# A change to a kernel

A Trainium2 kernel in raw Bass. Each change is traced through the code before it is run; then its result is given, and at the end why.

## The inputs

From the reference program:

~~~python
D_MODEL = 1024
BATCH = 1
SEQ = 256
DEPTH = 1
N_HEADS = 8
HEAD_DIM = 128
ATTN_WIDTH = N_HEADS * HEAD_DIM
ROPE_THETA = 10000.0
IDX_HEADS = 8
IDX_DIM = 64
IDX_TOPK_MAX = 256
Q_BLOCK = 32
SGU_GROUPS = 8
SGU_WIDTH = 1024
SGU_GROUP_DIM = SGU_WIDTH // SGU_GROUPS
CHUNK = 128
N_GROUPS = 4
EXPERTS_PER_GROUP = 8
N_EXPERTS = N_GROUPS * EXPERTS_PER_GROUP
TOP_K_INNER = 2
D_EXPERT = 256
NORM_EPS = 1e-6
SPLIT_SIZES = (ATTN_WIDTH, ATTN_WIDTH, ATTN_WIDTH,
               IDX_HEADS * IDX_DIM, IDX_DIM, IDX_HEADS,
               SGU_WIDTH, SGU_WIDTH,
               D_MODEL, D_MODEL)
D_IN_PROJ = sum(SPLIT_SIZES)
HEAD_DIM_2 = 64
A_HEADS = 4
B_HEADS = 4
C_HEADS = 8
C_KV_HEADS = 2
A_W = A_HEADS * HEAD_DIM_2
B_W = B_HEADS * HEAD_DIM_2
C_QW = C_HEADS * HEAD_DIM_2
C_KVW = C_KV_HEADS * HEAD_DIM_2
N_BRANCH = 3
IN_SIZES = (A_W, A_W, A_W, B_W, B_W, B_W, B_HEADS, C_QW, C_KVW, C_KVW, D_MODEL, D_MODEL, D_MODEL)
IN_COLS = sum(IN_SIZES)
MOBA_BLOCK = 256
def setup_inputs(seed=0):
    out = dict(first_inputs(seed))
    for name, value in second_inputs(seed + 1).items():
        if name != "x":
            out[name + "_2"] = value
    return out
def setup_inputs(seed=0):
    import zlib
    import numpy as np
    out = dict(_drawn_inputs(seed))
    spreads = {}
    factors = {'sgu_norm_g': 2.796,
     'b_router_group': 4.862,
     'b_router_expert': 3.831,
     'ln1_2': 2.712,
     'sinks_2': 5.041,
     'conv_b_2': 3.824,
     'ln2_2': 3.273}
    for name, (base, spread) in spreads.items():
        noise = np.random.default_rng([zlib.crc32(name.encode()), seed]).standard_normal(out[name].shape)
        drawn = base * np.exp(spread * noise) if base else spread * noise
        out[name] = __import__('jax').numpy.asarray(drawn.astype(out[name].dtype))
    for name, factor in factors.items():
        out[name] = (out[name] * factor).astype(out[name].dtype)
    return out
~~~

## The kernel

This version passes the check below. Parts that the changes do not touch are left out, as marked.

~~~python
import numpy as np
import concourse.bass as bass
from concourse import mybir
from contextlib import ExitStack
P = 128
S = 256
NT = S // P
D = 1024
KT = D // P
HEADS = 8
IDX_HEADS = 8
IDX_DIM = 64
# ... lines 13 to 15 left out
EXPERTS = 32
FE = 256
BANK = 512
UNIT = 512
STAGES = 2
QUAD = 4
TOPK_ROUNDS = SELECT // 8
POOL_SPLITS = (("pc", 0), ("wo2", 0))
CAP = P // QUAD
QUADS = EXPERTS // QUAD
# ... lines 26 to 64 left out
def schedule():
# ... lines 66 to 184 left out
    for n, u in enumerate(units):
# ... lines 186 to 189 left out
        u["size"] = {"kiwi": KT * P, "kvc": KT * 260}.get(u["name"], KT * UNIT)
# ... lines 191 to 195 left out
def two_blocks(nc, a, out):
# ... lines 197 to 202 left out
    with ctx:
        def sb(name, shape, dt=fp32):
            return ctx.enter_context(nc.sbuf_tensor(name, shape, dt))
        def sem(name):
            return ctx.enter_context(nc.semaphore(name))
# ... lines 208 to 214 left out
        stage = at_kib("stage", 0, [P, STAGES, KT * UNIT])
        w_hi = at_kib("w_hi", 32, [P, STAGES, KT * UNIT], r32)
        w_lo = at_kib("w_lo", 64, [P, STAGES, KT * UNIT], r32)
        moe_ring = at_kib("moe_ring", 0, [P, 3, 2 * KT * UNIT])
        up_odd = at_kib("up_odd", 136, [P, 2, KT // 2, UNIT])
        up_odd_c = at_kib("up_odd_c", 96, [P, KT // 2, UNIT])
        up_odd_d = at_kib("up_odd_d", 152, [P, KT // 2, UNIT])
        down_odd_a = at_kib("down_odd_a", 176, [P, 2, 2, D])
        down_odd_b = at_kib("down_odd_b", 104, [P, 2, 2, D])
        h_tok = at_kib("h_tok", 96, [P, NT, D])
# ... lines 225 to 232 left out
        v_tok = at_kib("v_tok", 136, [P, NT, D])
# ... lines 234 to 236 left out
        sv = at_kib("sv", 152, [P, NT * D])
        sv_tok = sv[:, :].rearrange("p (t d) -> p t d", t=NT)
        gate_sv = sv[:, :].rearrange("p (f t) -> p f t", t=S)
        down_hi = at_kib("down_hi", 152, [P, 2 * D], r32)
        gate_ga = at_kib("gate_ga", 160, [P, KT, S])
        sgu_bias = gate_ga[:, 4:8, :].rearrange("p f t -> p (f t)")
        down_lo = at_kib("down_lo", 160, [P, 2 * D], r32)
        down_hi9 = at_kib("down_hi9", 0, [P, 2 * D], r32)
        down_lo9 = at_kib("down_lo9", 8, [P, 2 * D], r32)
        y_tok = at_kib("y_tok", 104, [P, NT, D])
        y_junk = at_kib("y_junk", 112, [P, NT, D])
# ... lines 248 to 250 left out
        wide_g = at_kib("wide_g", 160, [P, D])
        choice = at_kib("choice", 192, [P, NT, D])
        router_rows = at_kib("router_rows", 164, [P, S])
        mreg = at_kib("mreg", 168, [P, NT * D])
# ... lines 255 to 257 left out
        rope_a = mreg[:, 0:2 * BANK].rearrange("p (b n) -> p b n", b=2)
        rope_b = mreg[:, 2 * BANK:4 * BANK].rearrange("p (b n) -> p b n", b=2)
# ... lines 260 to 264 left out
        sgu_raw = oreg[:, 0:D].rearrange("p (g s) -> p g s", g=8)
        sgu_wt = oreg[:, D:2 * D].rearrange("p (g t) -> p g t", g=8)
# ... lines 267 to 269 left out
        stage_b = at_kib("stage_b", 176, [P, KT * UNIT])
# ... lines 271 to 281 left out
        forget = [v_tok[:, 0, 640:D], v_tok[:, 1, 640:D], qk[:, 13 * S:13 * S + 384], qk[:, 13 * S + 384:16 * S]]
# ... lines 283 to 300 left out
        sgu_mv, sgu_st = cell(4), cell(24)
        logf, lf2, cum = cell(8), cell(8), cell(8)
        npass_i = cell(1).bitcast(i32)
        rows_a, rows_b = qk[:, 0:P], qk[0:88, P:2 * P]
        rel_lhs, bucket = qk[0:34, 2 * P:2 * P + 12], qk[0:34, 512:512 + SKEW]
        rel_row = qk[0:12, 1024:1024 + SKEW]
        pos_i = k_feat[:, 0, :].bitcast(i32)
        ang, turns = k_feat[:, 1:3, :], k_feat[:, 3:5, :]
        lg = choice[:, 0, 0:72].rearrange("p (t e) -> p t e", t=NT)
        g_cell = [choice[:, 0, 128 + 16 * n:136 + 16 * n].rearrange("p (t g) -> p t g", t=NT) for n in range(8)]
        e_cell = [choice[:, 1, 64 * n:64 * n + 64].rearrange("p (t e) -> p t e", t=NT) for n in range(10)]
        one_cell = [choice[:, 0, 320 + 2 * n:322 + 2 * n] for n in range(16)]
        pick = qk[:, 0:256].rearrange("p (t e c) -> p t e c", t=NT, e=QUAD)
        pick_gate = qk[:, 256:512].rearrange("p (t e c) -> p t e c", t=NT, e=QUAD)
        spread = qk[:, 512:768]
        xg = qk[:, 768:1792].rearrange("p (k c) -> p k c", k=KT)
        silu_g, act_tok = qk[:, 1792:2048], qk[:, 2048:2304]
        act_feat = qk[:, 2304:2560].rearrange("p (f c) -> p f c", f=2)
        y_slots = qk[:, 2560:3584]
        conv = qk[:, 0:2048].rearrange("p (b m t) -> p b m t", b=2, m=4)
        silu_ff = qk[:, 2048:3072].rearrange("p (b n) -> p b n", b=2)
        ps = ctx.enter_context(nc.psum_tensor("ps", [P, 8, BANK], fp32))
        bias_rows = nc.dram_tensor("bias_rows", [12, COPIES, SKEW], fp32).ap()
        loaded = [sem(f"loaded{n}") for n in range(STAGES)]
        hi_ready, lo_ready, pool_lo_ready = sem("hi_ready"), sem("lo_ready"), sem("pool_lo_ready")
        act_split, dve_split = sem("act_split"), sem("dve_split")
        router_in, router_done = sem("router_in"), sem("router_done")
        router_zero, rows_ready = sem("router_zero"), sem("rows_ready")
        gain_in, vec_in, tab_in, misc_in, pos_in = sem("gain_in"), sem("vec_in"), sem("tab_in"), sem("misc_in"), sem("pos_in")
        x_in = [sem(f"x_in{n}") for n in range(NT)]
        bias_out, bias_in, normf_in, lnf_in, out_done = sem("bias_out"), sem("bias_in"), sem("normf_in"), sem("lnf_in"), sem("out_done")
        pj_full, at_full = sem("pj_full"), sem("at_full")
        pj_free = [sem(f"pj_free{n}") for n in range(4)]
        at_free = [sem(f"at_free{n}") for n in range(4)]
        dve_done, act_done, pool_done = sem("dve_done"), sem("act_done"), sem("pool_done")
        consts_ready = sem("consts_ready")
        vec_ready = sem("vec_ready")
        relrow_ready = sem("relrow_ready")
        squares, pow_ready, xs_ready, norm_tr = sem("squares"), sem("pow_ready"), sem("xs_ready"), sem("norm_tr")
        xf_act, xf_dve = sem("xf_act"), sem("xf_dve")
        ang_ready, trig_ready = sem("ang_ready"), sem("trig_ready")
        rope_parts, rope_added = sem("rope_parts"), sem("rope_added")
        score_added, score_ready = sem("score_added"), sem("score_ready")
        causal_ready, picked, mask_ready = sem("causal_ready"), sem("picked"), sem("mask_ready")
        sgu_var, sgu_pow, sgu_normed = sem("sgu_var"), sem("sgu_pow"), sem("sgu_normed")
        sguw_masked, mixed = sem("sguw_masked"), sem("mixed")
        lmax_ready, exp_done, rinv_ready = sem("lmax_ready"), sem("exp_done"), sem("rinv_ready")
        p_normed, av_hi = sem("p_normed"), sem("av_hi")
        gated, pab_added, merged_ready, h_ready = sem("gated"), sem("pab_added"), sem("merged_ready"), sem("h_ready")
        router_exp, sel_ready, npass_ready = sem("router_exp"), sem("sel_ready"), sem("npass_ready")
        pos_updated = sem("pos_updated")
        moe_in = [sem(f"moe_in{n}") for n in range(5)]
        pick_ready, gate_pick_ready = sem("pick_ready"), sem("gate_pick_ready")
        gather_a, gather_b, spread_full, spread_ready = sem("gather_a"), sem("gather_b"), sem("spread_full"), sem("spread_ready")
        xg_a, xg_b, up_a, up_full = sem("xg_a"), sem("xg_b"), sem("up_a"), sem("up_full")
        silu_ready, act_ready, act_tr, actf_ready = sem("silu_ready"), sem("act_ready"), sem("act_tr"), sem("actf_ready")
        down_a, down_b, y_a, y_b, scattered = sem("down_a"), sem("down_b"), sem("y_a"), sem("y_b"), sem("scattered")
        scaled, squares_g, ms_ready, rstd_ready = sem("scaled"), sem("squares_g"), sem("ms_ready"), sem("rstd_ready")
        logf_ready, exp_f, ln_f, forget_ready, cum_ready = sem("logf_ready"), sem("exp_f"), sem("ln_f"), sem("forget_ready"), sem("cum_ready")
        esink_ready = sem("esink_ready")
        ff_up_in, ff_down_in = [sem(f"ff_up_in{n}") for n in range(2)], [sem(f"ff_down_in{n}") for n in range(2)]
        ff_hi, ff_lo, ffd_hi, ffd_lo = sem("ff_hi"), sem("ff_lo"), sem("ffd_hi"), sem("ffd_lo")
        ff_act_hi, ff_act_lo = sem("ff_act_hi"), sem("ff_act_lo")
        ff_up, ff_tap, ff_half, ff_conv, ff_silu, ff_act, ff_down = sem("ff_up"), sem("ff_tap"), sem("ff_half"), sem("ff_conv"), sem("ff_silu"), sem("ff_act"), sem("ff_down")
        ff_down0 = sem("ff_down0")
        y_ready = [sem(f"y_ready{n}") for n in range(NT)]
        block = ctx.enter_context(nc.Block())
        class Chain:
            def __init__(self, eng, done):
                self.eng, self.done, self.n = eng, done, 0
            def step(self, ins):
                self.n += 1
                ins.then_inc(self.done, 1)
                self.eng.wait_ge(self.done, self.n)
        def pj_wait_free(eng, n):
            if n >= 4:
                eng.wait_ge(pj_free[n % 4], n // 4)
        def at_wait_free(eng, n):
            if n >= 4:
                eng.wait_ge(at_free[n % 4], n // 4)
        def wait_read(eng, op, kind, i):
            n = where[kind, i]
            for b in range(4):
                if n >= b:
                    eng.wait_ge((pj_free if op == "pj" else at_free)[b], (n - b) // 4 + 1)
        def norm_bank(i, b):
            at = next(n for n, s in enumerate(steps) if s["op"] == "norm" and s["i"] == i)
            after = next(s for s in steps[at:] if s["op"] in ("pj", "ffn"))
            return (after.get("n", 0) + b) % 4
        def wait_split(eng, n, half=1):
            done = [s for s in steps if s["op"] == "split" and (s["unit"], s["half"]) <= (n, half)]
            pool = sum(s["pool"] for s in done)
            first = 2 if n > 0 else half + 1
            eng.wait_ge(lo_ready, first + len(done) - pool)
            if pool:
                eng.wait_ge(pool_lo_ready, pool)
        def col(tensor, base, u):
            if isinstance(u, int):
                return tensor[:, base + 2 * u:base + 2 * u + 1]
            return tensor[:, bass.ds(u * 2 + base, 1)]
        def staged(n):
            return stage[:, units[n]["stage"], :]
        def staged3(n, cols=UNIT):
            return staged(n)[:, 0:KT * cols].rearrange("p (k c) -> p k c", c=cols)
        def parts(n, cols=UNIT):
            return [w[:, n % STAGES, 0:KT * UNIT // cols * cols].rearrange("p (k c) -> p k c", c=cols) for w in (w_hi, w_lo)]
        def ff_stage(p):
            return stage_b[:, :] if p == 0 else stage[:, 0, :]
        def ff_down_pair(u):
            if not isinstance(u, int) or u < FFN_UNITS - 2:
                return down_hi[:, :], down_lo[:, :]
            if u == FFN_UNITS - 2:
                return down_hi9[:, :], down_lo9[:, :]
            return w_hi[:, 0, 0:2 * D], w_lo[:, 0, 0:2 * D]
        def ff_down_stage(p):
            return stage[:, 1, 2 * D * p:2 * D * (p + 1)]
        def head2(h):
            if h < HEADS_A:
                return "a", h // 2, 2 + h // 2, h % 2, h * HD2, h
            if h < HEADS_A + HEADS_B:
                b = h - HEADS_A
                return "b", 4 + b // 2, 6 + b // 2, b % 2, 256 + b * HD2, b
            c = h - HEADS_A - HEADS_B
# ... lines 424 to 434 stand in the diff
        def out2(h):
            kind, qt, _, half, _, _ = head2(h)
            return slice(half * HD2, half * HD2 + HD2), {"a": qt, "b": qt - 2, "c": qt - 4}[kind]
        @block.sync
        def _(eng):
            w_in = a["w_in"][0].rearrange("(k p) n -> p k n", p=P)
            w_in2 = a["w_in_2"][0].rearrange("(k p) n -> p k n", p=P)
            wa = a["w_branch_a"][0].rearrange("(k p) n -> p k n", p=P)
            wb = a["w_branch_b"][0].rearrange("(k p) n -> p k n", p=P)
            wo = a["w_out"][0].rearrange("(k p) n -> p k n", p=P)
            wo2 = a["w_o_2"][0].rearrange("(k p) n -> p k n", p=P)
            first = {"qi": QI0, "q": Q0, "k": K0, "v": V0, "su": SU0, "sv": SV0, "ga": GA0, "gb": GB0}
            def load(n):
                u = units[n]
                name, i, full = u["name"], u["i"], loaded[u["stage"]]
                if name == "kiwi":
                    eng.dma_start(staged3(n, P), w_in[:, :, KI0:KI0 + P]).then_inc(full, 16)
                elif name in first:
                    c = first[name] + i * UNIT
                    eng.dma_start(staged3(n), w_in[:, :, c:c + UNIT]).then_inc(full, 16)
                elif name in ("wa", "wb", "wo", "wo2"):
                    w = {"wa": wa, "wb": wb, "wo": wo, "wo2": wo2}[name]
                    eng.dma_start(staged3(n), w[:, :, i * UNIT:(i + 1) * UNIT]).then_inc(full, 16)
                elif name == "kvc":
                    dst = staged3(n, 260)
                    eng.dma_start(dst[:, :, 0:256], w_in2[:, :, KC0:KC0 + 256]).then_inc(full, 16)
                    eng.dma_start(dst[:, :, 256:260], w_in2[:, :, FB0:FB0 + 4]).then_inc(full, 16)
                elif name in ("qka", "vaqb", "kbvb"):
                    c = {"qka": 0, "vaqb": 512, "kbvb": 1024}[name]
                    eng.dma_start(staged3(n), w_in2[:, :, c:c + UNIT]).then_inc(full, 16)
                elif name == "qc":
                    dst = staged(n).rearrange("p (k i j c) -> p k i j c", k=KT, j=2, c=HD2)
                    src = w_in2[:, :, QC0:QC0 + UNIT].rearrange("p k (j i c) -> p k j i c", j=2, c=HD2)
                    for j in range(2):
                        for k in range(KT):
                            eng.dma_start(dst[:, k, :, j, :], src[:, k, j, :, :]).then_inc(full, 16)
                elif name == "g2":
                    c = GATE0 + i * UNIT
                    eng.dma_start(staged3(n), w_in2[:, :, c:c + UNIT]).then_inc(full, 16)
                elif name == "pab":
                    dst = staged(n).rearrange("p (k c) -> p k c", c=D)
                    eng.dma_start(dst[:, 0:2, :], a["w_pa_2"][0].rearrange("(k p) n -> p k n", p=P)).then_inc(full, 16)
                    eng.dma_start(dst[:, 2:4, :], a["w_pb_2"][0].rearrange("(k p) n -> p k n", p=P)).then_inc(full, 16)
                elif name == "pc":
                    dst = staged(n).rearrange("p (k c) -> p k c", c=D)
                    src = a["w_pc_2"][0].rearrange("(j k p) n -> j p k n", j=2, p=HD2)
                    for j in range(2):
                        eng.dma_start(dst[j * HD2:(j + 1) * HD2, :, :], src[j]).then_inc(full, 16)
            x_view = a["x"][0].rearrange("(t p) d -> p t d", p=P)
            for t in range(NT):
                eng.dma_start(h_tok[:, t, :], x_view[:, t, :]).then_inc(x_in[t], 16)
            eng.dma_start(rows_a[0:8], a["norm1_g"][0].rearrange("(f p) -> f p", p=P)).then_inc(gain_in, 16)
            def small_loads():
                rows = [(rows_a[8:16], a["sgu_norm_g"][0]), (rows_a[24:32], a["ln1_2"][0]),
                        (rows_a[32:40], a["ln2_2"][0]), (rows_a[40:84], a["conv_b_2"][0]), (rows_a[84:128], a["conv_w_2"][0, 0])]
                for dst, src in rows:
                    eng.dma_start(dst, src.rearrange("(f p) -> f p", p=P)).then_inc(vec_in, 16)
                for s in range(2):
                    eng.dma_start(rows_a[16 + 4 * s:20 + 4 * s], a["norm2_g"][0, s * BANK:(s + 1) * BANK].rearrange("(p k) -> k p", k=4),
                                  allow_slow_non_contiguous=True).then_inc(vec_in, 16)
                eng.dma_start(rows_b, a["conv_w_2"][0, 1:3].rearrange("w (f p) -> (w f) p", p=P)).then_inc(vec_in, 16)
                eng.dma_start(rel_lhs[0:32], a["rel_bias_2"]).then_inc(tab_in, 16)
                eng.dma_start(rel_lhs[32:34], a["c_masked"]).then_inc(tab_in, 16)
                eng.dma_start(bucket, a["c_bucket"]).then_inc(tab_in, 16)
                eng.dma_start(sgu_raw, a["sgu_w"][0].rearrange("g t s -> t g s")).then_inc(misc_in, 16)
                eng.dma_start(sgu_bias, a["sgu_b"][0].rearrange("g t -> (g t)").unsqueeze(0).broadcast_to([P, D])).then_inc(misc_in, 16)
                eng.dma_start(b_router[:, 0:GROUPS], a["b_router_group"].broadcast_to([P, GROUPS])).then_inc(misc_in, 16)
                eng.dma_start(b_router[:, GROUPS:], a["b_router_expert"].broadcast_to([P, EXPERTS])).then_inc(misc_in, 16)
                eng.dma_start(b_f, a["b_f_2"].broadcast_to([P, HEADS_B])).then_inc(misc_in, 16)
                eng.dma_start(sinks, a["sinks_2"].broadcast_to([P, HEADS_C])).then_inc(misc_in, 16)
# ... lines 505 to 531 stand in the diff
                if n >= STAGES:
                    wait_split(eng, n - STAGES)
                load(n)
                if n == units_one - 2:
                    eng.wait_ge(pj_full, where["wa", 3] + 1)
                    load_up(1, 1, 0, low)
                    load_down(1, 1, low)
            assert units_one % STAGES == 0 and STAGES == 2
            wait_split(eng, units_one - 2)
            load_up(0, 0, 0, low)
            eng.wait_ge(merged_ready, 4)
            eng.wait_ge(router_zero, 1)
            for s in range(2):
                k = slice(4 * s, 4 * s + 4)
                eng.dma_start(w_router[:, k, 0:GROUPS],
                              a["w_router_group"][0].rearrange("(s p k) n -> s p k n", s=2, p=P)[s]).then_inc(router_in, 16)
                eng.dma_start(w_router[:, k, GROUPS:GROUPS + EXPERTS],
                              a["w_router_expert"][0].rearrange("(s p k) n -> s p k n", s=2, p=P)[s]).then_inc(router_in, 16)
            wait_split(eng, units_one - 1)
            load_up(0, 0, 0, high)
            eng.wait_ge(pj_full, units[units_one - 2]["read"])
            load_up(0, 0, 1, low)
            load_down(0, 0, low)
            eng.wait_ge(pj_full, units[units_one - 1]["read"])
            load_up(0, 0, 1, high)
            load_down(0, 0, high)
            eng.wait_ge(norm_tr, 8)
            load_up(1, 1, 0, range(2, 3))
            eng.wait_ge(pj_full, where["router", 0] + 1)
            load_up(1, 1, 0, range(3, 4))
            load_down(1, 1, high)
            load_rest(0)
            eng.wait_ge(npass_ready, 1)
            passes = eng.value_load(npass_i[0:1, 0:1], min_val=1, max_val=S // CAP)
            with eng.If(passes > 1):
                with eng.Fori(1, passes) as r:
# ... lines 568 to 578 stand in the diff
                    eng.wait_ge(bias_out, 16)
                    eng.wait_ge(down_b, passes * QUADS)
                    for p in range(0, P, COPIES):
                        skewed = bass.AP(bias_rows.tensor, P - 1 - p, [[SKEW - 1, COPIES], [COPIES * SKEW, 12], [1, S]])
                        eng.dma_start(bias2[p:p + COPIES], skewed).then_inc(bias_in, 16)
                if n < units_one + STAGES:
                    eng.wait_ge(up_a, passes * QUADS)
                else:
                    wait_split(eng, n - STAGES)
                load(n)
            w_up2 = a["w_up_2"][0].rearrange("(k p) (b n) -> b p k n", p=P, b=2)
            w_down2 = a["w_down_2"][0].rearrange("(f p) n -> p f n", p=P)
            def load_ff(u, p):
                static = isinstance(u, int)
                if not static or u >= 2:
                    eng.wait_ge(ff_lo, u * 2 - 2)
                cols = slice(u * 256, u * 256 + 256) if static else bass.ds(u * 256, 256)
                for b in range(2):
                    dst = ff_stage(p).rearrange("p (k b c) -> p k b c", k=KT, b=2)[:, :, b, :]
                    eng.dma_start(dst, w_up2[b][:, :, cols]).then_inc(ff_up_in[p], 16)
                if not static or u >= 2:
                    eng.wait_ge(ffd_lo, u - 1)
                rows = slice(2 * u, 2 * u + 2) if static else bass.ds(u * 2, 2)
                eng.dma_start(ff_down_stage(p).rearrange("p (m c) -> p m c", m=2), w_down2[:, rows, :]).then_inc(ff_down_in[p], 16)
            assert len(units) % 2 == 1
            eng.wait_ge(dve_split, 12)
            wait_split(eng, len(units) - 2)
            load_ff(0, 0)
            wait_split(eng, len(units) - 1)
            load_ff(1, 1)
            eng.wait_ge(h_ready, 8)
            eng.dma_start(wide_g2, a["ln_f_2"].unsqueeze(0).broadcast_to([P, D])).then_inc(lnf_in, 16)
            with eng.Fori(1, FFN_UNITS // 2) as i:
                load_ff(i * 2, 0)
                load_ff(i * 2 + 1, 1)
            load_ff(FFN_UNITS - 1, 0)
            eng.wait_ge(y_ready[0], 1)
            eng.dma_start(out[0].rearrange("(t p) d -> p t d", p=P)[:, 0, :], y_tok[:, 0, :]).then_inc(out_done, 16)
            eng.wait_ge(out_done, 16 * NT)
        @block.tensor
        def _(eng):
            mm = eng.matmul
            eng.wait_ge(consts_ready, 3)
            def three(out, still, moving, first, last):
                mm(out, still[0], moving[0], start=first, stop=False)
                mm(out, still[0], moving[1], start=False, stop=False)
                return mm(out, still[1], moving[0], start=False, stop=last)
            coming = []
            def wait_coming(k):
                while coming and coming[0][0] <= k:
# ... lines 629 to 641 left out
            def fill_pj(s):
# ... lines 643 to 654 left out
                if s["unit"] is not None:
                    w = parts(s["unit"], {"kiwi": P, "kvc": 260, "pab": D, "pc": D}.get(kind, UNIT))
# ... lines 657 to 676 left out
                elif kind in ("v", "sv"):
                    last = by_tokens(bank, 0, BANK, i % 2, w, 0)
# ... lines 679 to 688 left out
                elif kind in ("wo", "wo2"):
                    last = by_tokens(bank, 0, BANK, i % 2, w, 0)
# ... lines 691 to 760 left out
                elif kind == "pt":
                    eng.wait_ge(p_normed, i + 1)
                    for c in range(3):
                        last = eng.transpose(ps[:, bank, c * P:(c + 1) * P], lp[:, i % 2, c * P:(c + 1) * P], ident[:, :])
                elif kind == "av":
                    wait_read(eng, "at", "pt", i)
                    if i == 0:
                        wait_read(eng, "pj", "v", 3)
                    if i < HEADS:
                        o, v0, v1 = ps[:, bank, 0:S], v_tok[:, 0, i * P:(i + 1) * P], v_tok[:, 1, i * P:(i + 1) * P]
                    else:
                        _, _, _, half, c, _ = head2(i - HEADS)
                        o = ps[half * HD2:half * HD2 + HD2, bank, 0:S]
                        v0, v1 = v_tok[:, 0, c:c + HD2], v_tok[:, 1, c:c + HD2]
                    mm(o, v0, ptb[:, i % 2, 0:S], start=True, stop=False)
                    last = mm(o[:, P:S], v1, ptb[:, i % 2, S:384], start=False, stop=True)
                elif kind == "cum":
                    eng.wait_ge(logf_ready, 1)
                    lf = logf.rearrange("p (t h) -> p t h", t=NT)
                    for t in range(NT):
                        for j in range(t + 1):
                            last = mm(ps[:, bank, 4 * t:4 * t + 4], tri[:, (t - j) * P:(t - j + 1) * P], lf[:, j, :],
                                      start=(j == 0), stop=(j == t))
                elif kind == "cumrow":
                    lf = logf.rearrange("p (t h) -> p t h", t=NT)
                    mm(ps[:, bank, 0:S], lf[:, 0, i:i + 1].broadcast_to([P, P]), tri[:, :], start=True, stop=False)
                    last = mm(ps[:, bank, P:S], lf[:, 1, i:i + 1].broadcast_to([P, P]), tri[:, 0:P], start=False, stop=True)
                last.then_inc(at_full, 1)
            def residual_into_psum():
                for b in range(4):
                    fills = sum(1 for s in steps[:steps.index(cur)] if s["op"] == "at" and s["n"] % 4 == b)
                    eng.wait_ge(at_free[b], fills)
                before = sum(1 for s in steps[:steps.index(cur)] if s.get("kind") in ("wo", "wo2"))
                eng.wait_ge(h_ready, before)
                for t in range(NT):
                    for hf in range(2):
                        mm(ps[:, 4 + 2 * t + hf, :], ident[:, :], h_tok[:, t, hf * BANK:(hf + 1) * BANK],
                           start=True, stop=False, skip_group_check=True)
            def norm(i):
                for t in range(NT):
                    eng.wait_ge(xs_ready, NT * i + t + 1)
                    for k in range(KT):
                        bank, c = norm_bank(i, k // 2), (k % 2) * S + t * P
                        fills = sum(1 for s in steps[:steps.index(cur)] if s["op"] == "pj" and s["n"] % 4 == bank)
                        if t == 0 and k % 2 == 0 and fills:
                            eng.wait_ge(pj_free[bank], fills)
                        last = eng.transpose(ps[:, bank, c:c + P], xs_tok[:, t, k * P:(k + 1) * P], ident[:, :])
                        if t == NT - 1 and k % 2 == 1:
                            last.then_inc(norm_tr, 1)
                    if t == 0 and i in (1, 3):
# ... lines 811 to 817 stand in the diff
                for half in range(2):
                    for kk in range(4):
                        k = 4 * half + kk
                        for t in range(NT):
                            last = mm(ps[:, half, kk * P:(kk + 1) * P], xs_tok[:, t, k * P:(k + 1) * P],
                                      pick[:, t, :, :].rearrange("p e c -> p (e c)"), start=(t == 0), stop=(t == 1))
                    last.then_inc((gather_a, gather_b)[half], 1)
                eng.wait_ge(gate_pick_ready, it + 1)
                eng.wait_ge(actf_ready, it + 1)
                for t in range(NT):
                    last = eng.transpose(ps[:, 3, t * P:(t + 1) * P],
                                         pick_gate[:, t, :, :].rearrange("p e c -> p (e c)"), ident[:, :])
                last.then_inc(spread_full, 1)
                eng.wait_ge(act_ready, it + 1)
                for half in range(2):
                    eng.wait_ge((xg_a, xg_b)[half], it + 1)
                    if half == 0:
                        eng.wait_ge(moe_in[(0, 4)[p]], it * 32 + (64, 32)[p])
                    else:
                        eng.wait_ge(moe_in[1], it * 64 + 64)
                    for kk in range(4):
# ... lines 839 to 845 stand in the diff
                for f in range(2):
                    last = eng.transpose(ps[:, 3, S + f * P:S + (f + 1) * P], act_tok[:, f:2 * P:2], ident[:, :])
                last.then_inc(act_tr, 1)
                eng.wait_ge(actf_ready, it + 2)
                eng.wait_ge(moe_in[2 + p], (it - p) * (8 * QUAD) + 16 * QUAD)
                for half in range(2):
# ... lines 852 to 858 stand in the diff
                for half in range(2):
                    eng.wait_ge((y_a, y_b)[half], it + 2)
                    for t in range(NT):
                        last = mm(ps[:, 4 + 2 * t + half, :], spread[:, t * P:(t + 1) * P],
                                  y_slots[:, half * BANK:(half + 1) * BANK], start=False, stop=False,
                                  skip_group_check=True)
                last.then_inc(scattered, 1)
            def moe():
                for primed in (y_a, y_b, act_ready, actf_ready, spread_full, scattered):
                    eng.sem_inc(primed, 1)
# ... lines 869 to 877 stand in the diff
                def up(u, p):
                    eng.wait_ge(ff_lo, u * 2 + 2)
                    if not isinstance(u, int) or u >= 2:
                        eng.wait_ge(ff_conv, u)
                    w = parts(1 - p)
                    for m in range(4):
                        last = by_features(2 * p + m // 2, (m % 2) * S, w, m * P)
                    last.then_inc(ff_up, 1)
                def down(u, p):
                    eng.wait_ge(ffd_lo, u + 1)
                    eng.wait_ge(ff_act_lo, u + 1)
                    pair = ff_down_pair(u)
                    order = [(m, t, hf) for m in range(2) for t in range(NT) for hf in range(2)]
                    if isinstance(u, int) and u == FFN_UNITS - 1:
                        order = [(m, t, hf) for t in range(NT) for hf in range(2) for m in range(2)]
                    for m, t, hf in order:
                        still = [x[:, p, m, t * P:(t + 1) * P] for x in (act_hi, act_lo)]
                        c = m * D + hf * BANK
                        moving = [x[:, c:c + BANK] for x in pair]
                        for b, f in ((0, 0), (0, 1), (1, 0)):
                            last = mm(ps[:, 4 + 2 * t + hf, :], still[b], moving[f], start=False, stop=False,
                                      skip_group_check=True)
                        if isinstance(u, int) and u == FFN_UNITS - 1 and (m, t, hf) == (1, 0, 1):
                            last.then_inc(ff_down0, 1)
                    last.then_inc(ff_down, 1)
                up(0, 0)
                with eng.Fori(0, (FFN_UNITS - 3) // 2) as i:
                    up(i * 2 + 1, 1)
                    down(i * 2, 0)
                    up(i * 2 + 2, 0)
                    down(i * 2 + 1, 1)
                up(FFN_UNITS - 2, 1)
                up(FFN_UNITS - 1, 0)
                down(FFN_UNITS - 3, 0)
                down(FFN_UNITS - 2, 1)
                down(FFN_UNITS - 1, 0)
            for cur in steps:
                if cur["op"] == "pj":
                    fill_pj(cur)
                elif cur["op"] == "at":
                    fill_at(cur)
                elif cur["op"] == "norm":
                    norm(cur["i"])
                elif cur["op"] == "moe":
                    moe()
                elif cur["op"] == "ffn":
                    ffn()
        @block.scalar
        def _(eng):
# ... lines 927 to 973 left out
            def evac_pj(s):
# ... lines 975 to 980 left out
                if kind == "v":
                    act(v_tok[:, i % 2, (i // 2) * BANK:(i // 2 + 1) * BANK], src, ACT.Copy).then_inc(free, 1)
                elif kind == "sv":
                    act(sv_tok[:, i % 2, (i // 2) * BANK:(i // 2 + 1) * BANK], src, ACT.Gelu_apprx_tanh).then_inc(free, 1)
# ... lines 985 to 1064 left out
            def moe():
                eng.wait_ge(pj_full, where["router", 0] + 1)
                eng.dma_start(wide_g[:, :], a["norm_f_g"].unsqueeze(0).broadcast_to([P, D])).then_inc(normf_in, 16)
                eng.wait_ge(npass_ready, 1)
                passes = eng.value_load(npass_i[0:1, 0:1], min_val=1, max_val=S // CAP)
                with eng.Fori(0, passes) as r:
                    with eng.Fori(0, QUADS) as q:
                        it = r * QUADS + q
                        eng.wait_ge(spread_full, it + 2)
                        eng.wait_ge(scattered, it + 1)
                        act(spread, ps[:, 3, 0:S], ACT.Copy).then_inc(spread_ready, 1)
                        eng.wait_ge(up_full, it + 1)
                        act(silu_g, ps[:, 2, 0:S], ACT.Silu).then_inc(silu_ready, 1)
                        eng.wait_ge(act_tr, it + 1)
                        act(act_feat, ps[:, 3, S:2 * S].rearrange("p (f c) -> p f c", f=2), ACT.Copy).then_inc(actf_ready, 1)
                        eng.wait_ge(down_a, it + 1)
                        act(y_slots[:, 0:BANK], ps[:, 0, :], ACT.Copy).then_inc(y_a, 1)
                squares_of_psum(scattered, passes * QUADS + 1)
# ... lines 1083 to 1090 left out
            def ff_split_up(u, p):
# ... lines 1092 to 1096 left out
                for half in range(2):
                    cols = slice(half * KT * UNIT // 2, (half + 1) * KT * UNIT // 2)
                    act(w_hi[:, 1 - p, cols], ff_stage(p)[:, cols], ACT.Copy).then_inc(ff_hi, 1)
            def ffn():
# ... lines 1101 to 1129 left out
                with eng.Fori(0, (FFN_UNITS - 3) // 2) as i:
# ... lines 1131 to 1139 left out
            for s in steps:
# ... lines 1141 to 1166 left out
                elif s["op"] == "last":
                    eng.wait_ge(rstd_ready, 2)
                    eng.wait_ge(scaled, 4)
                    act(y_tok[:, 1, BANK:D], h_tok[:, 1, BANK:D], ACT.Copy, scale=rstd[:, 1:2]).then_inc(y_ready[1], 1)
# ... lines 1171 to 1173 left out
        def _(eng):
# ... lines 1175 to 1230 left out
            def ff_split_up(u, p):
                for half in range(2):
                    eng.wait_ge(ff_hi, u * 2 + half + 1)
                    cols = slice(half * KT * UNIT // 2, (half + 1) * KT * UNIT // 2)
# ... lines 1235 to 1293 left out
            def evac_pj(s):
# ... lines 1295 to 1330 left out
                elif kind in ("wo", "wo2"):
                    eng.wait_ge(pj_full, n + 1)
                    t, hf = i % 2, i // 2
                    part = h_tok[:, t, hf * BANK:(hf + 1) * BANK]
# ... lines 1335 to 1528 left out
            def sgunorm():
# ... lines 1530 to 1533 left out
                for t in range(NT):
                    for hf in range(2):
                        last = eng.bn_stats(st[:, t, hf, :], sv_tok[:, t, hf * BANK:(hf + 1) * BANK])
# ... lines 1537 to 1547 left out
            def moe():
# ... lines 1549 to 1551 left out
                with eng.Fori(0, passes) as r:
                    with eng.Fori(0, QUADS) as q:
                        it = r * QUADS + q
                        eng.wait_ge(spread_full, it + 1)
                        slots = iota32.unsqueeze(1).broadcast_to([P, QUAD, CAP])
                        for t in range(NT):
                            of = rank[:, t, bass.ds(q * QUAD, QUAD)].unsqueeze(2).broadcast_to([P, QUAD, CAP])
                            last = tt(pick[:, t, :, :], slots, of, ALU.is_equal)
                        last.then_inc(pick_ready, 1)
                        eng.wait_ge(pick_ready, it + 1)
                        for t in range(NT):
                            of = gate[:, t, bass.ds(q * QUAD, QUAD)].unsqueeze(2).broadcast_to([P, QUAD, CAP])
                            last = tt(pick_gate[:, t, :, :], pick[:, t, :, :], of, ALU.mult)
                        last.then_inc(gate_pick_ready, 1)
                        for half in range(2):
                            eng.wait_ge((gather_a, gather_b)[half], it + 1)
# ... lines 1568 to 1570 left out
                        eng.wait_ge(silu_ready, it + 1)
                        tt(act_tok, silu_g, ps[:, 2, S:2 * S], ALU.mult).then_inc(act_ready, 1)
                        eng.wait_ge(down_b, it + 1)
                        eng.tensor_copy(y_slots[:, BANK:2 * BANK], ps[:, 1, :]).then_inc(y_b, 1)
# ... lines 1575 to 1577 left out
                scale_psum(scattered, passes * QUADS + 1, wide_g[:, :], normf_in)
            def ffn():
# ... lines 1580 to 1609 left out
                with eng.Fori(0, (FFN_UNITS - 3) // 2) as i:
# ... lines 1611 to 1621 left out
            def between_norm():
# ... lines 1623 to 1627 left out
                step(ts(ms, ms, 1.0 / D, EPS, ALU.mult, ALU.add))
# ... lines 1629 to 1637 left out
            def last_norm(t):
# ... lines 1639 to 1643 left out
                n = (D, BANK)[t]
# ... lines 1645 to 1673 left out
        def _(eng):
# ... lines 1675 to 1689 left out
            def power(count, tile=slice(0, NT)):
                eng.wait_ge(squares, count)
                step(eng.tensor_scalar(ms[:, tile], ss[:, tile], 1.0 / D, EPS, ALU.mult, ALU.add))
# ... lines 1693 to 1755 left out
def kernel(**inputs):
# ... lines 1757 to 1764 left out
    y = nc.dram_tensor("out_y", (1, S, D), mybir.dt.float32, kind="ExternalOutput").ap()
# ... lines 1766 to 1768 left out
~~~

## The check

Each version is built for the chip and then run in the instruction-level simulator with its race detector on. The run must end, and the outputs must be finite and agree with the reference within bounds. A version can fail by a data race, a semaphore race, a deadlock, NaN or inf, wrong values, a read of memory that it has not written, or a refusal by the build. The simulator fills memory that was never written with NaN and refuses most reads of bytes that still belong to an earlier tile.

## Change 1, to the kernel above

~~~diff
--- before.py
+++ after.py
@@ -424,11 +424,18 @@
             return "c", 8 + c % 4, 12, c // 4, 512 + (c // 4) * HD2, HEADS_A + c
         moe_up = [moe_ring[:, n, :].rearrange("p (e k c) -> p e k c", e=QUAD, k=4) for n in range(2)]
         moe_down = moe_ring[:, 2, :].rearrange("p (e f c) -> p e f c", e=QUAD, f=2)
-        def expert_up(p, half, j):
+        up_last = [x[:, n, :, :].rearrange("p f c -> p (f c)").rearrange("p (k c) -> p k c", c=UNIT)
+                   for x in (down_odd_a, down_odd_b) for n in range(2)]
+        down_last = [moe_up[1][:, j, :, :].rearrange("p k c -> p (k c)").rearrange("p (f c) -> p f c", c=D) for j in range(QUAD)]
+        def expert_up(p, half, j, last=False):
+            if last and half == 1:
+                return up_last[j]
             if (p, half) == (1, 0):
                 return up_odd[:, j, :, :] if j < 2 else (up_odd_c, up_odd_d)[j - 2][:, :, :]
             return moe_up[half][:, j, :, :]
-        def expert_down(p, j):
+        def expert_down(p, j, last=False):
+            if last:
+                return down_last[j]
             if p == 0:
                 return moe_down[:, j, :, :]
             return (down_odd_a if j < 2 else down_odd_b)[:, j % 2, :, :]
@@ -505,27 +512,33 @@
             w_up = a["w_expert_in"][0].rearrange("e (s p k) n -> s p e k n", s=2, p=P)
             w_down = a["w_expert_out"][0].rearrange("e (p f) n -> p e f n", p=P)
             low, high = range(0, 2), range(2, 4)
-            def load_up(q, p, half, experts=range(QUAD)):
+            def load_up(q, p, half, experts=range(QUAD), last=False):
                 for j in experts:
                     e = slice(q * QUAD + j, q * QUAD + j + 1) if isinstance(q, int) else bass.ds(q * QUAD + j, 1)
                     src = w_up[half][:, e, :, :].rearrange("p e k n -> p (e k n)")
-                    eng.dma_start(expert_up(p, half, j).rearrange("p k n -> p (k n)"), src).then_inc(moe_in[4 if (p, half) == (1, 0) else half], 16)
-            def load_down(q, p, experts=range(QUAD)):
+                    eng.dma_start(expert_up(p, half, j, last).rearrange("p k n -> p (k n)"), src).then_inc(moe_in[4 if (p, half) == (1, 0) else half], 16)
+            def load_down(q, p, experts=range(QUAD), last=False):
                 for j in experts:
                     e = slice(q * QUAD + j, q * QUAD + j + 1) if isinstance(q, int) else bass.ds(q * QUAD + j, 1)
                     src = w_down[:, e, :, :].rearrange("p e f n -> p (e f n)")
-                    eng.dma_start(expert_down(p, j).rearrange("p f n -> p (f n)"), src).then_inc(moe_in[2 + p], 16)
+                    eng.dma_start(expert_down(p, j, last).rearrange("p f n -> p (f n)"), src).then_inc(moe_in[2 + p], 16)
             def load_rest(it0):
-                with eng.Fori(0, QUADS // 2 - 1) as i:
+                def next_quad(i, p):
+                    eng.wait_ge(up_a, i * 2 + 1 + p + it0)
+                    load_up(i * 2 + 2 + p, p, 0)
+                    eng.wait_ge(up_full, i * 2 + 1 + p + it0)
+                    load_up(i * 2 + 1 + p, 1 - p, 1)
+                    eng.wait_ge(down_b, i * 2 + 1 + p + it0)
+                with eng.Fori(0, QUADS // 2 - 2) as i:
                     for p in range(2):
-                        eng.wait_ge(up_a, i * 2 + 1 + p + it0)
-                        load_up(i * 2 + 2 + p, p, 0)
-                        eng.wait_ge(up_full, i * 2 + 1 + p + it0)
-                        load_up(i * 2 + 1 + p, 1 - p, 1)
-                        eng.wait_ge(down_b, i * 2 + 1 + p + it0)
+                        next_quad(i, p)
                         load_down(i * 2 + 2 + p, p)
+                next_quad(QUADS // 2 - 2, 0)
+                load_down(QUADS - 2, 0)
+                next_quad(QUADS // 2 - 2, 1)
+                load_up(QUADS - 1, 1, 1, last=True)
                 eng.wait_ge(up_full, QUADS - 1 + it0)
-                load_up(QUADS - 1, 1, 1)
+                load_down(QUADS - 1, 1, last=True)
             for n in range(units_one):
                 if n == STAGES:
                     small_loads()
@@ -568,11 +581,11 @@
                     eng.wait_ge(up_a, r * QUADS)
                     load_up(0, 0, 0)
                     load_up(1, 1, 0)
-                    eng.wait_ge(up_full, r * QUADS)
+                    eng.wait_ge(down_b, r * QUADS - 1)
+                    load_down(0, 0)
+                    eng.wait_ge(down_b, r * QUADS)
                     load_up(0, 0, 1)
-                    for p in range(2):
-                        eng.wait_ge(down_b, r * QUADS - 1 + p)
-                        load_down(p, p)
+                    load_down(1, 1)
                     load_rest(r * QUADS)
             for n in range(units_one, len(units)):
                 if n == units_one + STAGES:
@@ -811,7 +824,7 @@
                         residual_into_psum()
                 for k in range(KT):
                     coming.append((k, lambda k=k: eng.wait_ge(xf_dve, KT * i + max(k, 1) + 1)))
-            def quad(it, p):
+            def quad(it, p, final=False):
                 eng.wait_ge(pick_ready, it + 1)
                 eng.wait_ge(y_a, it + 1)
                 eng.wait_ge(y_b, it + 1)
@@ -839,7 +852,7 @@
                         k = 4 * half + kk
                         for j in range(QUAD):
                             last = mm(ps[CAP * j:CAP * (j + 1), 2, :], xg[:, k, CAP * j:CAP * (j + 1)],
-                                      expert_up(p, half, j)[:, kk, :], start=(k == 0), stop=(k == KT - 1),
+                                      expert_up(p, half, j, final)[:, kk, :], start=(k == 0), stop=(k == KT - 1),
                                       skip_group_check=True)
                     last.then_inc((up_a, up_full)[half], 1)
                 eng.wait_ge(act_ready, it + 2)
@@ -852,7 +865,7 @@
                     for f in range(2):
                         for j in range(QUAD):
                             last = mm(ps[CAP * j:CAP * (j + 1), half, :], act_feat[:, f, CAP * j:CAP * (j + 1)],
-                                      expert_down(p, j)[:, f, half * BANK:(half + 1) * BANK], start=(f == 0), stop=(f == 1),
+                                      expert_down(p, j, final)[:, f, half * BANK:(half + 1) * BANK], start=(f == 0), stop=(f == 1),
                                       skip_group_check=True)
                     last.then_inc((down_a, down_b)[half], 1)
                 eng.wait_ge(spread_ready, it + 1)
@@ -869,9 +882,11 @@
                 eng.wait_ge(npass_ready, 1)
                 passes = eng.value_load(npass_i[0:1, 0:1], min_val=1, max_val=S // CAP)
                 with eng.Fori(0, passes) as r:
-                    with eng.Fori(0, QUADS // 2) as i:
+                    with eng.Fori(0, QUADS // 2 - 1) as i:
                         for p in range(2):
                             quad(r * QUADS + i * 2 + p, p)
+                    quad(r * QUADS + QUADS - 2, 0)
+                    quad(r * QUADS + QUADS - 1, 1, True)
             def ffn():
                 for primed in (ff_conv, ff_down):
                     eng.sem_inc(primed, 1)
~~~

### Trace

1. Hunks in diff order.
   - Hunk 1: new views `up_last` (four 8 KiB pieces of `down_odd_a` and `down_odd_b`) and `down_last` (the four pieces of `moe_up[1]`), plus a `last` argument on `expert_up` and `expert_down`.
   - Hunk 2: `load_up` and `load_down` pass `last` on. `load_rest` is peeled: the loop runs `QUADS // 2 - 2` trips, then quads 6 and 7 are loaded explicitly. It touches `moe_in[0..4]`, `up_a`, `up_full` and `down_b`.
   - Hunk 3: the start of a later pass is reordered, with `load_up(0, 0, 1)` and `load_down(1, 1)` now after `down_b >= r * QUADS`.
   - Hunks 4 to 6: `quad` takes `final` and reads through the new views.
   - Hunk 7: the tensor loop runs three trips of two quads, then quads 6 and 7.

2. Addresses and shapes. `moe_ring` holds 32 KiB per slot, so `moe_up[0]` is 0 to 32 KiB, `moe_up[1]` 32 to 64 and `moe_down` 64 to 96. `down_odd_a` is 176 to 192 and `down_odd_b` 104 to 120. One piece of `up_last` is 2 x 1024 floats, regrouped as k=4, c=512. One piece of `down_last` is 4 x 512 floats, regrouped as f=2, c=1024. Both are contiguous 8 KiB. The matmul operands stay [P, 512] fp32 in SBUF, as wide as before. No new allocation is made.

3. Quad counts on the tensor engine. With QUADS = 32/4 = 8, the loop gives i = 0, 1, 2 and quads 0 to 5, then 6 with p=0 and 7 with p=1, final. That is eight quads per pass, so `passes * QUADS` still matches `up_a`, `up_full`, `down_b` and `scattered`.

4. `load_rest` by hand with it0 = 0.
   - i=0, p=0: `up_a >= 1`, load quad 2 half 0; `up_full >= 1`, load quad 1 half 1; `down_b >= 1`, load down 2.
   - i=1, p=1: `up_a >= 4`, load quad 5 half 0; `up_full >= 4`, load quad 4 half 1; `down_b >= 4`, load down 5.
   - `next_quad(2, 0)`: `up_a >= 5`, quad 6 half 0; `up_full >= 5`, quad 5 half 1; `down_b >= 5`, then down 6.
   - `next_quad(2, 1)`: `up_a >= 6`, quad 7 half 0; `up_full >= 6`, quad 6 half 1 into 32 to 64 KiB; `down_b >= 6`.
   - Then quad 7 half 1 into `up_last`; `up_full >= 7`; down 7 into `down_last`.
   Every load is issued exactly once.

5. Does quad 7 half 1 overwrite something still read? Its bytes are quad 5's down weights. `down_b` is not among the primed semaphores, so `down_b >= 6` means quad 5's last down matmul completed. Those bytes are free.

6. Does down 7 overwrite quad 6's upper half? `eng.wait_ge(up_full, QUADS - 1 + it0)` waits for 7, which is quad 6's last up matmul. Quad 7 does not read `moe_up[1]` for its up product. That too is ordered.

7. Can quad 6's wait be met by the wrong increments? The tensor engine waits `eng.wait_ge(moe_in[1], it * 64 + 64)`, which is 448 for quad 6 and 512 for quad 7. Every half-1 load goes to `moe_in[1]`, since the selector is `moe_in[4 if (p, half) == (1, 0) else half]`, and `last` does not alter it. Before quad 6's load the count is 384.
   - Quad 6's four DMAs add 64, and quad 7's four add 64.
   - Between the two groups the sync engine executes only `eng.wait_ge(down_b, i * 2 + 1 + p + it0)`, with value 6. That concerns quad 5's down product, which reads `down_odd` and waits on `moe_in[3]`. It says nothing about quad 6's DMAs.
   - Quad 7's DMAs can therefore be in flight with quad 6's on one semaphore, and the wait for 448 can be filled partly by quad 7's increments.

8. Does the queue order close that? Both groups are issued from sync. The Trainium skill's page "DMA: Bandwidth & Descriptors" says each of up to 16 engines posts its own +1, that completion is not FIFO per issuing engine, and that two DMAs in flight sharing one semaphore let an earlier wait pass early. An engine running ahead can post for quad 7 while a slower one still owes quad 6. Queue order does not close it.

9. Was the overlap there before? In the old code quad 7 half 1 was issued after `up_full >= 7`. Quad 6 had then already passed 448, so its four loads had landed. Each earlier half-1 load is likewise preceded by `up_full` of the quad before. The removed order was the one that kept a single group in flight on `moe_in[1]`. The even and odd half-0 loads, which do overlap, use separate `moe_in[0]` and `moe_in[4]`.

10. Is the overlap real in time? Quad 6's load is 4 x 1 MiB, issued once quad 5's up product ends. Quad 5's down product needs only the activation, the transposes and 16 matmuls, all without quad 6's weights. At about 360 GB/s, 4 MiB needs over 11 µs, so quad 7's group is probably issued while quad 6's still moves. It happens in pass 0, whatever `npass_i` holds.

11. Other moved semaphores. `moe_in[0]` for quad 6 waits 6*32+64 = 256, and its load follows `up_a >= 5`, after quad 4 consumed 192. `moe_in[4]` for quad 7 waits 7*32+32 = 256, after `up_a >= 6`. `moe_in[3]` for quad 7 waits 6*32+64 = 256; down 7 is issued after quad 5 finished. None of these has two pending groups.

12. A later pass. `down_b >= 8r-1` frees `moe_down` from quad 6. `down_b >= 8r` frees both `moe_up[1]`, now quad 7's down weights, and `down_odd`. In-order matmul completion makes `down_b` cover the earlier `up_full`. The tensor engine finishes quad 7 without needing these loads, so no cycle appears.

13. After the experts. The next unit loads go to `stage`, 0 to 32 KiB, after `up_a >= passes * QUADS`; quad 7 reads nothing there. `w_hi` covers 32 to 64 KiB, now read by quad 7's down product. The scalar engine reaches `squares_of_psum(scattered, passes * QUADS + 1)` before later work, after that read. Some split lines are left out and are not judged.

14. Weighing. Addresses, shapes and slot reuse hold. The fault is on `moe_in[1]`: the wait for 448 can be met by increments of quad 6's and quad 7's loads, with nothing ordering the second group behind that wait. The same hole would let quad 6 read `moe_up[1]` before it has landed, a data race as a consequence, but the ambiguous wait is its cause and comes first. The forecast is a semaphore race; the remaining doubt is whether the detector treats loads of one issuing queue as ordered.

Verdict before the run: it fails with a semaphore race (chance of passing: 17 in 100).

### Result

The version failed with a semaphore race.

~~~text
SemaphoreRace: PE (I-3243) waits for semaphore $173 moe_in1 >= 448, which can be met by SP (I-389) (incremented it to 400), SP (I-390) (incremented it to 416), SP (I-391) (incremented it to 432), SP (I-392) (incremented it to 448) and also by SP (I-394) (incremented it to 464), SP (I-395) (incremented it to 480), SP (I-396) (incremented it to 496), SP (I-397) (incremented it to 512): on hardware the wait may pass after either.
~~~

## Trying a fix

Step 7 found it: the PE wait `moe_in1 >= 448` counts quad 6's four SP increments, 400 to 448, yet quad 7's, 464 to 512, may arrive first. A repair can order the second group after the first group's increments; one sync wait does, before the early load.

~~~diff
--- before.py
+++ after.py
@@ -537,4 +537,5 @@
                 load_down(QUADS - 2, 0)
                 next_quad(QUADS // 2 - 2, 1)
+                eng.wait_ge(moe_in[1], it0 * 64 + (QUADS - 1) * 64)
                 load_up(QUADS - 1, 1, 1, last=True)
                 eng.wait_ge(up_full, QUADS - 1 + it0)
~~~

Before quad 7's group, `moe_in[1]` has received seven groups of 64 in this pass, so the sync wait for `it0 * 64 + 448` needs all of quad 6's increments and depends on no compute. Quad 7's increments then follow those that the PE wait counted. The count also fits later passes, and no cycle arises. The remaining risk is a hidden race on the reused 32 to 64 KiB after the experts, whose split lines are partly left out. Chance of passing: 88 in 100.

The patched version passed the check.

The run confirms that holding the sync engine until `moe_in[1]` reaches `it0 * 64 + (QUADS - 1) * 64` cures the race; the patched version was not run on a chip. The proposal says that a repair can order the second group after the first group's increments; ordering it after the wait for 448 would also do, as `up_full` >= 7 did in the old code. The patch gives up the overlap between quad 6's and quad 7's upper-half loads. Quad 7's load still needs no `up_full` of 7. The pass does not show whether a later pass over the experts ran. The forecast's worry after the experts rested on left-out lines.

## Why change 1 failed

The message and the Trainium skill's page "DMA: Bandwidth & Descriptors" give the rule: increments from two loads in flight on one semaphore can fill a count early, whatever the issuing queue. Before the change, `up_full` >= 7 protected these lines, because quad 6 can raise it only after its own wait on `moe_in[1]`. A chip would be harmed, because quad 6 could read weights that have not landed.

The trace in hindsight. The forecast was right. Steps 7 and 8 decided it, and step 9 correctly names the removed protection.

Step 10 is false in "needs only the activation, the transposes and 16 matmuls": quad 5's down product also waits on `moe_in[3]` for (5 - 1) × 32 + 64 = 192. Those loads were issued earlier, so the overlap still stands.

The result settles step 14's doubt: the checker does not treat the completion increments of these two load groups as ordered, although both are issued from sync. The early read of `moe_up[1]` named there as a consequence was not reported by the run; in the patched version, quad 6's loads have landed before quad 7's group can add to the count. Step 13 leaned partly on left-out split lines.

To carry over. When a DMA load is hoisted above a wait on its consumer's progress, check whether the previous load group on the same semaphore has landed or been consumed by then. If both groups can be in flight, the earlier count does not prove that the earlier group has landed, even from one issuing queue.
